# A change to a kernel

A Trainium2 kernel in raw Bass. Each change is traced through the code before it is run; then its result is given, and at the end why.

## The inputs

From the reference program:

~~~python
D_MODEL = 1024
BATCH = 1
SEQ = 512
DEPTH = 1
DEC_BATCH = 1
DEC_SEQ = 512
PAST_LEN = 128
GRID_W = 64
HA = 4
DK_A = 128
DV_A = 128
CONV_K = 5
CHUNK = 64
HB = 8
DH_B = 64
WIN_ROWS = 8
WIN_COLS = 16
N_EXPERTS = 16
EC_FACTOR = 2
D_EXPERT = 2048
RMS_EPS = 1e-6
N_MOD = 6
A_QKV_W = HA * DK_A * 2 + HA * DV_A
A_Z_W = HA * DV_A
A_W = HA * DV_A
B_W = HB * DH_B
IN_WIDTHS = (A_QKV_W, A_Z_W, 2 * HA, 2 * HA, B_W, B_W, B_W, D_MODEL, D_MODEL)
IN_WIDTH = sum(IN_WIDTHS)
kernel_name = "hybrid_deltanet_natten_ec_moe_encoder"
_drawn_inputs = setup_inputs
def setup_inputs(seed: int = 0) -> dict:
    key = jax.random.key(seed)
    ks = jax.random.split(key, 24)
    nrm = lambda k, shp, s: jax.random.normal(k, shp, jnp.float32) * s
    dt = jnp.exp(jax.random.uniform(ks[10], (DEPTH, 2, HA), jnp.float32,
                                    minval=float(np.log(1e-3)), maxval=float(np.log(1e-1))))
    return {
        "x_prompt": nrm(ks[0], (BATCH, SEQ, D_MODEL), 1.0),
        "x_sample": nrm(ks[1], (DEC_BATCH, DEC_SEQ, D_MODEL), 1.0),
        "c_prompt": nrm(ks[2], (BATCH, D_MODEL), 1.0),
        "c_sample": nrm(ks[3], (DEC_BATCH, D_MODEL), 1.0),
        "w_ada": nrm(ks[4], (DEPTH, D_MODEL, N_MOD * D_MODEL), D_MODEL ** -0.5),
        "b_ada": nrm(ks[5], (DEPTH, N_MOD * D_MODEL), 0.02),
        "norm1_g": 1.0 + nrm(ks[6], (DEPTH, D_MODEL), 0.02),
        "w_in": nrm(ks[7], (DEPTH, D_MODEL, IN_WIDTH), D_MODEL ** -0.5),
        "conv_w": nrm(ks[8], (DEPTH, CONV_K, A_QKV_W), CONV_K ** -0.5),
        "a_log": jnp.log(jax.random.uniform(ks[9], (DEPTH, 2, HA), jnp.float32, minval=1.0, maxval=16.0)),
        "dt_bias": dt + jnp.log(-jnp.expm1(-dt)),
        "gn_w": 1.0 + nrm(ks[11], (DEPTH, DV_A), 0.02),
        "rpb": nrm(ks[12], (DEPTH, HB, 2 * WIN_ROWS - 1, 2 * WIN_COLS - 1), 0.02),
        "w_oa": nrm(ks[13], (DEPTH, A_W, D_MODEL), A_W ** -0.5),
        "w_ob": nrm(ks[14], (DEPTH, B_W, D_MODEL), B_W ** -0.5),
        "w_out": nrm(ks[15], (DEPTH, D_MODEL, D_MODEL), D_MODEL ** -0.5),
        "norm2_g": 1.0 + nrm(ks[16], (DEPTH, D_MODEL), 0.02),
        "w_router": nrm(ks[17], (DEPTH, D_MODEL, N_EXPERTS), D_MODEL ** -0.5),
        "w_gate": nrm(ks[18], (DEPTH, N_EXPERTS, D_MODEL, D_EXPERT), D_MODEL ** -0.5),
        "w_up": nrm(ks[19], (DEPTH, N_EXPERTS, D_MODEL, D_EXPERT), D_MODEL ** -0.5),
        "w_down": nrm(ks[20], (DEPTH, N_EXPERTS, D_EXPERT, D_MODEL), D_EXPERT ** -0.5),
        "final_g": 1.0 + nrm(ks[21], (D_MODEL,), 0.02),
    }
def setup_inputs(seed=0):
    import zlib
    import numpy as np
    out = dict(_drawn_inputs(seed))
    spreads = {}
    factors = {'norm1_g': 3.298, 'gn_w': 4.468, 'rpb': 7.283, 'norm2_g': 2.814, 'final_g': 2.756}
    for name, (base, spread) in spreads.items():
        noise = np.random.default_rng([zlib.crc32(name.encode()), seed]).standard_normal(out[name].shape)
        drawn = base * np.exp(spread * noise) if base else spread * noise
        out[name] = __import__('jax').numpy.asarray(drawn.astype(out[name].dtype))
    for name, factor in factors.items():
        out[name] = (out[name] * factor).astype(out[name].dtype)
    return out
~~~

## The kernel

This version passes the check below. Parts that the changes do not touch are left out, as marked.

~~~python
from contextlib import ExitStack
import concourse.bass as bass
from concourse import mybir
F32 = mybir.dt.float32
F32R = mybir.dt.float32r
U32 = mybir.dt.uint32
ALU = mybir.AluOpType
ACT = mybir.ActivationFunctionType
AX_X = mybir.AxisListType.X
P = 128
D_MODEL = 1024
SEQ = 512
GROUPS = 2
TOK = GROUPS * SEQ
KD = D_MODEL // P
TPG = SEQ // P
# ... lines 17 to 22 left out
CHUNK = 64
NCHUNK = SEQ // CHUNK
HB = 8
DH = 64
PAIRS = HB * DH // P
# ... lines 28 to 44 left out
GATE_TILE = 3 * HB * DH // P
BETA, CUM, ECUM, BECUM, EREST, LOGD, ETOT = range(7)
NQ = 8
VB, VN1, VC = 0, 16, 24
VROWS = 40
# ... lines 50 to 60 left out
    def __init__(self, eng, sem, before=0):
        self.eng, self.sem, self.before, self.n = eng, sem, before, 0
# ... lines 63 to 70 left out
def bcast(ap, axis, n):
    ap = ap.unsqueeze(axis)
    shape = list(ap.shape)
    shape[axis] = n
    return ap.to_broadcast(shape)
# ... lines 76 to 82 left out
    m["ones"] = sb("ones", [P, P])
# ... lines 84 to 88 left out
    m["tab"] = sb("tab", [P, NQ, NT, 2 * HA])
# ... lines 90 to 96 left out
    first = {"levelmask": sb("levelmask", [P, 2, LEVELS, CHUNK]), "posmask": sb("posmask", [P, 2, CHUNK]),
             "uptoc": sb("uptoc", [P, 2, CHUNK]), "identc": sb("identc", [P, CHUNK]),
             "cqkv": sb("cqkv", [P, 2, 3, SEQ])}
# ... lines 100 to 106 left out
    both = first["cqkv"][:, :, :, :].rearrange("p i b c -> p (i b c)")
# ... lines 108 to 112 left out
    first["out_kept"] = [sem(f"out_kept{i}") for i in range(4)]
# ... lines 114 to 120 left out
A_TILES = 4 * HA
PROJ_TILES = A_TILES + GATE_TILE
# ... lines 123 to 139 left out
def phase_front(nc, a, m, ps, conv_dram, early_dram, mod_dram, first):
    NU = PROJ_TILES * GROUPS
# ... lines 142 to 148 left out
    with ExitStack() as ctx:
# ... lines 150 to 155 left out
        hT, hh, hl, tab = m["hT"], m["hh"], m["hl"], m["tab"]
# ... lines 157 to 160 left out
        rows = sb("rows", [VROWS, P])
# ... lines 162 to 190 left out
        half = sb("half", [P, 2, P])
# ... lines 192 to 227 left out
        out_kept = first["out_kept"]
# ... lines 229 to 257 left out
        with nc.Block() as block:
# ... lines 259 to 635 left out
            def _(dve):
# ... lines 637 to 685 left out
                def decay(part):
# ... lines 687 to 727 left out
                        sd.did(dve.tensor_scalar(first["posmask"][own, d, :], m["upto"][own, 1 - d, own], -BIG, BIG,
                                                 ALU.mult, ALU.add))
# ... lines 730 to 756 left out
                for u in range(NU):
# ... lines 758 to 765 left out
                    if u == 2 * A_TILES + 1:
# ... lines 767 to 771 left out
                        for part in range(2):
                            dve.wait_ge(ada_ps, KD * (part + 2))
                            dve.tensor_tensor(brow[:, part, :], ps[:, 5 + part, :], brow[:, part, :], ALU.add).then_inc(mod_done, 1)
# ... lines 775 to 784 left out
def load_gate(eng, a, first, tile):
    w = a["w_in"].rearrange("a (k p) n -> p (a k) n", p=P)
    eng.dma_start(first["wg"][tile % 2], w[:, :, OFF_GA + tile * P:OFF_GA + (tile + 1) * P]).then_inc(first["wg_in"][tile % 2], 16)
def phase_deltanet(nc, a, m, ps, conv_dram, early_dram, first):
# ... lines 789 to 794 stand in the diff
    HALVES = [slice(0, CHUNK), slice(CHUNK, P)]
    HW = TPG * CHUNK
    with ExitStack() as ctx:
# ... lines 798 to 803 left out
        vnew = [sb(f"vnew{d}", [P, TPG, P]) for d in range(2)]
        wT = [sb(f"wT{d}", [P, TPG, 2, CHUNK]) for d in range(2)]
        qn = sb("qn", [P, TPG, P])
        kn = sb("kn", [P, TPG, P])
        qnT = sb("qnT", [P, TPG, P])
        knT = sb("knT", [P, TPG, P])
        vb = [sb(f"vb{d}", [P, TPG, P]) for d in range(2)]
        spare = m["obT"][:, :, :].rearrange("p h t -> p (h t)")
        kbe = [spare[:, d * SEQ:(d + 1) * SEQ].rearrange("p (t c) -> p t c", t=TPG) for d in range(2)]
        kd = [spare[:, (2 + d) * SEQ:(3 + d) * SEQ].rearrange("p (t c) -> p t c", t=TPG) for d in range(2)]
        qe = [sb(f"qe{d}", [P, TPG, P]) for d in range(2)]
        qeT = [[sb(f"qeT{i}{d}", [P, TPG, P]) for d in range(2)] for i in range(2)]
        gsum = [sb(f"gsum{d}", [P, TPG, CHUNK]) for d in range(2)]
        dec = [sb(f"dec{d}", [P, TPG, CHUNK]) for d in range(2)]
        xb = [sb(f"xb{d}", [P, TPG, CHUNK]) for d in range(2)]
        xq = [[sb(f"xq{i}{d}", [P, 2, TPG, CHUNK]) for d in range(2)] for i in range(2)]
        inv = [sb(f"inv{d}", [P, 2, TPG, CHUNK]) for d in range(2)]
        state = [spare[:, 4 * SEQ + d * TOK:4 * SEQ + (d + 1) * TOK].rearrange("p (i c) -> p i c", i=NCHUNK) for d in range(2)]
# ... lines 822 to 828 left out
        tokv_ps = sem("tokv_ps")
        kn_done = sem("kn_done")
        qn_done = sem("qn_done")
        vb_done = sem("vb_done")
        gsum_done = sem("gsum_done")
        row_ps = sem("row_ps")
        diff_done = sem("diff_done")
        dec_done = sem("dec_done")
        chn_ps = sem("chn_ps")
        chn_sb = sem("chn_sb")
        gram_ps = sem("gram_ps")
        x_done = [sem(f"x_done{d}") for d in range(2)]
        qk_done = [sem(f"qk_done{d}") for d in range(2)]
        qe_done = sem("qe_done")
        qeT_ps = sem("qeT_ps")
        qeT_sb = sem("qeT_sb")
        xq_ps = [sem(f"xq_ps{d}") for d in range(2)]
        xq_sb = [sem(f"xq_sb{d}") for d in range(2)]
        part_done = [sem(f"part_done{d}") for d in range(2)]
        inv0_done = [sem(f"inv0_done{d}") for d in range(2)]
# ... lines 849 to 854 left out
        invT_ps = [sem(f"invT_ps{d}") for d in range(2)]
        invT_sb = [sem(f"invT_sb{d}") for d in range(2)]
        u_ps = [sem(f"u_ps{d}") for d in range(2)]
        u_sb = [sem(f"u_sb{d}") for d in range(2)]
        w_ps = [sem(f"w_ps{d}") for d in range(2)]
        w_sb = [sem(f"w_sb{d}") for d in range(2)]
        ws_ps = [sem(f"ws_ps{d}") for d in range(2)]
        vnew_done = [sem(f"vnew_done{d}") for d in range(2)]
        kv_ps = [sem(f"kv_ps{d}") for d in range(2)]
        state_done = [sem(f"state_done{d}") for d in range(2)]
        o_ps = sem("o_ps")
# ... lines 866 to 868 left out
        on_done = sem("on_done")
        oT_ps = sem("oT_ps")
        oa_done = sem("oa_done")
        def chunks(d):
            return range(NCHUNK) if d == 0 else range(NCHUNK - 1, -1, -1)
        def place(c):
            return c // 2, HALVES[c % 2]
        def head(n, d):
            return d * HA + n // GROUPS
        def tiles(n):
            return slice(n % GROUPS * TPG, n % GROUPS * TPG + TPG)
        def bank(i, lo=0):
            return ps[:, i, lo:lo + HW].rearrange("p (t c) -> p t c", t=TPG)
        with nc.Block() as block:
# ... lines 883 to 896 left out
            def _(pool):
# ... lines 898 to 905 left out
                def make_gsum(n):
                    if n >= 1:
                        pool.wait_ge(row_ps, 2 * n)
                    for d in range(2):
                        pool.tensor_tensor(gsum[d][:, :, :], bcast(uptoc[:, d, :], 1, TPG),
                                           bcast(tab[:, LOGD, tiles(n), head(n, d)], 2, CHUNK), ALU.mult).then_inc(gsum_done, 1)
                def make_qe(n):
                    pool.wait_ge(qn_done, n + 1)
                    if n >= 1:
                        pool.wait_ge(qeT_ps, 2 * n)
                    for d in range(2):
                        times(qe[d], qn, ECUM, n, d).then_inc(qe_done, 1)
                def make_kbe(n):
                    pool.wait_ge(kn_done, n + 1)
                    for d in range(2):
                        if n >= 1:
                            pool.wait_ge(w_ps[d], n)
                        times(kbe[d], kn, BECUM, n, d).then_inc(kbe_done, 1)
                def make_inv0(n, d, side):
                    i = n % 2
# ... lines 926 to 932 stand in the diff
                        src = xq[i][d][:, 0, :, :]
                    pool.tensor_tensor(inv[d][:, side, :, :], src, bcast(levelmask[:, (d + side) % 2, 0, :], 1, TPG),
                                       ALU.mult).then_inc(part_done[d], 1)
                    pool.wait_ge(part_done[d], 2 * n + side + 1)
                    pool.tensor_tensor(inv[d][:, side, :, :], bcast(identc[:, :], 1, TPG), inv[d][:, side, :, :],
                                       ALU.subtract).then_inc(inv0_done[d], 1)
                def make_ro(n):
                    pool.wait_ge(mso_done, n + 1)
                    if n >= 1:
                        pool.wait_ge(on_done, n)
# ... lines 943 to 947 left out
                    make_inv0(n, 1, 1)
                make_gsum(0)
                make_qe(0)
# ... lines 951 to 963 stand in the diff
            def _(pe):
                ident = m["ident"][:, :]
                def turn(dst, src, done):
                    for t in range(TPG):
                        mm = pe.transpose(ps[:, dst, t * P:(t + 1) * P], src[:, t, :], ident)
                    mm.then_inc(done, 1)
                def token_major(dst, n, b, done):
                    for t in range(TPG):
                        mm = pe.transpose(ps[:, dst, t * P:(t + 1) * P], cqkv[:, n % 2, b, t * P:(t + 1) * P], ident)
                    mm.then_inc(done, 1)
                def tok_k(n):
# ... lines 975 to 1002 stand in the diff
                        pe.wait_ge(u_sb[i], n)
                    pe.wait_ge((kn_done, qn_done)[i], n + 1)
                    turn(i, (kn, qn)[i], chn_ps)
                def gram(n, i):
                    if n >= 1:
                        pe.wait_ge(w_sb[i], 2 * n)
                    pe.wait_ge(chn_sb, 2 * n + 1 + i)
                    for t in range(TPG):
                        for half in HALVES:
                            mm = pe.matmul(ps[half, 4 + 2 * i, t * CHUNK:(t + 1) * CHUNK], (knT, qnT)[i][:, t, half], knT[:, t, half],
                                           start=True, stop=True)
                    mm.then_inc(gram_ps, 1)
                def qe_turn(n, d):
                    pe.wait_ge(chn_sb, 2 * n + 1 + d)
                    pe.wait_ge(qe_done, 2 * n + d + 1)
                    turn(d, qe[d], qeT_ps)
                def small_turns(dst, lo, src):
                    for t in range(TPG):
                        for half in HALVES:
                            mm = pe.matmul(ps[half, dst, lo + t * CHUNK:lo + (t + 1) * CHUNK], src[half, t, :], identc[half, :],
                                           start=True, stop=True)
                    return mm
                def xq_turn(n, d):
                    dst = (2, 4)[d]
                    if d == 0:
                        pe.wait_ge(vb_done, 2 * n + 2)
                    else:
                        pe.wait_ge(x_done[0], n + 1)
                    pe.wait_ge(x_done[d], n + 1)
                    small_turns(dst, 0, xb[d])
                    pe.wait_ge(qk_done[d], n + 1)
# ... lines 1034 to 1041 stand in the diff
                        for half in HALVES:
                            mm = pe.matmul(ps[half, d, t * CHUNK:(t + 1) * CHUNK], xq[n % 2][d][half, 0, t, :], inv[d][half, 0, t, :],
# ... lines 1044 to 1082 stand in the diff
                        pe.wait_ge(state_done[d], n * NC1 + i)
                        pe.matmul(ps[half, 5 + 2 * d, 0:P], wT[d][:, t, half.start // CHUNK, :], state[d][:, i, :],
                                  start=True, stop=True).then_inc(ws_ps[d], 1)
                def scan_kv(n, i):
                    for d in range(2):
                        t, half = place(chunks(d)[i])
                        if i == 0:
                            pe.wait_ge(kd_done, 2 * n + 2)
                            pe.wait_ge(u_sb[d], n + 1)
                            pe.wait_ge(w_sb[d], 2 * n + 2)
                        else:
                            pe.wait_ge(vnew_done[d], n * NC1 + i)
                        if i < NC1:
                            pe.matmul(ps[:, 5 + 2 * d, P:2 * P], kd[d][half, t, :], vnew[d][half, t, :],
# ... lines 1097 to 1102 stand in the diff
                    for d in range(2):
                        for c in (2 * t, 2 * t + 1):
                            if chunks(d)[0] != c:
                                half = place(c)[1]
                                pe.matmul(ps[half, 3, cols], qeT[n % 2][d][:, t, half], state[d][:, chunks(d).index(c), :],
                                          start=False, stop=False)
                    for half in HALVES:
                        mm = pe.matmul(ps[half, 3, cols], qkT[1][half, t, :], vnew[1][half, t, :], start=False, stop=True)
                    return mm
                tok_k(0)
                tok_q(0)
                rows(0)
                channels(0, 0)
                channels(0, 1)
                tok_v(0)
                gram(0, 0)
                gram(0, 1)
                qe_turn(0, 0)
                qe_turn(0, 1)
                xq_turn(0, 0)
                xq_turn(0, 1)
                for n in range(NU):
                    more = n + 1 < NU
                    for lv in range(LV):
# ... lines 1127 to 1191 stand in the diff
                        act.wait_ge(o_ps, n - 1)
                    act.activation(xq[n % 2][d][:, :, :, :].rearrange("p s t c -> p (s t c)"), ps[:, (2, 4)[d], :], ACT.Copy).then_inc(xq_sb[d], 1)
                def squares(n):
                    act.wait_ge(o_ps, n + 1)
                    for t in range(TPG):
                        if n * TPG + t:
                            act.wait_ge(osq_done, n * TPG + t)
# ... lines 1199 to 1235 stand in the diff
                def normalize(dst, b, src, n, done):
                    h = n // GROUPS
                    dve.tensor_tensor(dst[:, :, :], ps[:, src, :].rearrange("p (t c) -> p t c", t=TPG),
                                      bcast(rqk[:, h, b, tiles(n)], 2, P), ALU.mult).then_inc(done, 1)
                def make_kn(n):
                    dve.wait_ge(tokk_ps, n + 1)
                    if n >= 1:
                        dve.wait_ge(kd_done, 2 * n)
                        dve.wait_ge(kbe_done, 2 * n)
                        dve.wait_ge(chn_ps, 2 * n)
                    normalize(kn, 1, 2, n, kn_done)
                def make_qn(n):
                    dve.wait_ge(tokq_ps, n + 1)
                    if n >= 1:
# ... lines 1250 to 1271 stand in the diff
                    if n >= 1:
                        dve.wait_ge(upd_ps[d], n * LV)
                    for t in range(TPG):
                        tt = n % GROUPS * TPG + t
                        ins = dve.scalar_tensor_tensor(out=xb[d][:, t, :], in0=ps[:, 4, t * CHUNK:(t + 1) * CHUNK],
                                                       scalar=tab[:, BETA, tt, head(n, d):head(n, d) + 1], in1=dec[d][:, t, :],
                                                       op0=ALU.mult, op1=ALU.mult)
                    ins.then_inc(x_done[d], 1)
                def make_qk(n, d):
                    dve.wait_ge(gram_ps, 2 * n + 2)
                    dve.wait_ge(x_done[d], n + 1)
                    dve.tensor_tensor(dec[d][:, :, :], bank(6), dec[d][:, :, :], ALU.mult).then_inc(qk_done[d], 1)
                def mean_square(n):
                    dve.wait_ge(osq_done, (n + 1) * TPG)
                    if n >= 1:
                        dve.wait_ge(ro_done, n)
                    dve.tensor_scalar(mso[:, :], ssqo[:, :], 1.0 / DK, EPS, ALU.mult, ALU.add).then_inc(mso_done, 1)
                def normed_out(n):
                    dve.wait_ge(ro_done, n + 1)
                    if n >= 1:
                        dve.wait_ge(oT_ps, n)
                    dve.tensor_tensor(on[:, :, :], ps[:, 3, :].rearrange("p (t c) -> p t c", t=TPG), bcast(ro[:, :], 2, P),
                                      ALU.mult).then_inc(on_done, 1)
                def gated_out(n):
                    h, g = divmod(n, GROUPS)
                    dve.wait_ge(oT_ps, n + 1)
                    dve.wait_ge(first["cz_in"][n % 2], 16 * (n // 2 + 1))
# ... lines 1299 to 1371 stand in the diff
        nc.clear_and_free_semaphores(sems)
        nc.all_engine_barrier()
def phase_attention(nc, a, m, ps, early_dram, first, late):
    NW = PAIRS * GROUPS * 2 * TPG
# ... lines 1376 to 1381 left out
    KIND_OF = [0, 1, 1, 2]
    KIND_AT = [0, 256, 640]
# ... lines 1384 to 1648 left out
TURNS = [("u", 0), ("g", 1), ("u", 1), ("d", 0), ("g", 2), ("u", 2), ("d", 1), ("g", 3), ("u", 3), ("d", 2), ("g", 0), ("d", 3)]
TURNS_LAST = TURNS[:10] + TURNS[11:]
RAW_SLOTS = 8
def load_half(eng, a, raw, raw_in, e, kind, n, half, slot, ahead=0):
# ... lines 1653 to 1720 left out
        first = sb("first_token", [NR, 1])
# ... lines 1722 to 2090 left out
    at = {turn: 2 * i for i, turn in enumerate(TURNS)}
# ... lines 2092 to 2428 left out
def build(nc, a, y):
# ... lines 2430 to 2434 left out
    with ExitStack() as outer:
        ps = outer.enter_context(nc.psum_tensor("ps", [P, 8, 512], F32))
# ... lines 2437 to 2448 left out
        with ExitStack() as ctx:
# ... lines 2450 to 2456 left out
            m["hh"], m["hl"] = [ctx.enter_context(nc.sbuf_tensor(name, [P, KD, TOK], F32R)) for name in ("h_high", "h_low")]
# ... lines 2458 to 2488 left out
~~~

## The check

Each version is built for the chip and then run in the instruction-level simulator with its race detector on. The run must end, and the outputs must be finite and agree with the reference within bounds. A version can fail by a data race, a semaphore race, a deadlock, NaN or inf, wrong values, a read of memory that it has not written, or a refusal by the build. The simulator fills memory that was never written with NaN and refuses most reads of bytes that still belong to an earlier tile. The race detector takes semaphore waits and drains, with what follows from them, as order. Queue order serves between TensorE's matmuls and transposes, except in the row-tile case below; on another engine it does not order a compute instruction's write after an earlier compute instruction's read, whatever the distance. It also counts as data races, when nothing orders them, two engines on one PSUM bank and 32-partition quadrant, reads included; two matmuls from different row tiles of one tiling mode into one bank and quadrant; and two Pool instructions in which different Q7 cores both read or both write the same 16 partitions, the cores being counted from each operand's start partition. A wait on an engine's compute instruction covers its earlier compute instructions. Most reads of SBUF or PSUM bytes last written under another tensor's name are refused, padding included.

## Change 1, to the kernel above

~~~diff
--- before.py
+++ after.py
@@ -789,6 +789,7 @@
     NU = HA * GROUPS
     LV = LEVELS - 1
     NC1 = NCHUNK - 1
+    SPLIT = NCHUNK // 2
     tab, rqk = m["tab"], m["rqk"]
     levelmask, posmask, uptoc, identc = first["levelmask"], first["posmask"], first["uptoc"], first["identc"]
     cqkv, cz = first["cqkv"], first["cz"]
@@ -926,7 +927,7 @@
                     if side == 0:
                         pool.wait_ge(x_done[d], n + 1)
                         if n >= 1:
-                            pool.wait_ge(w_ps[d], n)
+                            pool.wait_ge(u_ps[d], n)
                         src = xb[d][:, :, :]
                     else:
                         pool.wait_ge(xq_sb[d], n + 1)
@@ -951,13 +952,14 @@
                 make_kbe(0)
                 late(0)
                 for n in range(NU):
+                    if n + 1 < NU:
+                        make_gsum(n + 1)
                     make_kd(n)
                     if n >= 1:
                         make_ro(n - 1)
                     if n + 1 < NU:
-                        make_gsum(n + 1)
+                        make_kbe(n + 1)
                         make_qe(n + 1)
-                        make_kbe(n + 1)
                         late(n + 1)
                 make_ro(NU - 1)
             @block.tensor
@@ -975,28 +977,32 @@
                     pe.wait_ge(first["cqkv_in"][n % 2], 16 * (n // 2 + 1))
                     if n >= 1:
                         pe.wait_ge(xq_sb[0], n)
+                    if n >= 1:
+                        pe.wait_ge(diff_done, 2 * TPG * n + TPG)
                     token_major(2, n, 1, tokk_ps)
                 def tok_q(n):
                     if n >= 2:
                         pe.wait_ge(on_done, n - 1)
+                    if n >= 1:
+                        pe.wait_ge(diff_done, 2 * TPG * (n + 1))
                     token_major(3, n, 0, tokq_ps)
                 def out_turn(n):
                     pe.wait_ge(on_done, n + 1)
-                    if n + 2 <= NU:
-                        pe.wait_ge(kn_done, min(n + 3, NU))
+                    pe.wait_ge(kn_done, min(n + 3, NU))
                     turn(2, on, oT_ps)
                 def rows(n):
                     pe.wait_ge(gsum_done, 2 * n + 2)
+                    if n >= 1:
+                        pe.wait_ge(qn_done, n)
+                    for d in range(2):
+                        for half in HALVES:
+                            mm = pe.matmul(ps[half, (5 if n == 0 else 2) + (2 if n == 0 else 1) * d, 0:HW], m["ones"][half, 0:CHUNK], gsum[d][half, :, :],
+                                           start=True, stop=True)
+                        mm.then_inc(row_ps, 1)
+                def tok_v(n):
                     pe.wait_ge(kn_done, n + 1)
-                    pe.wait_ge(qn_done, n + 1)
                     if n >= 2:
                         pe.wait_ge(oa_done, n - 1)
-                    for d in range(2):
-                        for half in HALVES:
-                            mm = pe.matmul(ps[half, 2 + d, 0:HW], m["ones"][half, 0:CHUNK], gsum[d][half, :, :], start=True, stop=True)
-                        mm.then_inc(row_ps, 1)
-                def tok_v(n):
-                    pe.wait_ge(diff_done, 2 * TPG * n + TPG)
                     token_major(2, n, 2, tokv_ps)
                 def channels(n, i):
                     if n >= 1:
@@ -1034,8 +1040,9 @@
                     small_turns(dst, HW, dec[d]).then_inc(xq_ps[d], 1)
                 def y(n, lv, d):
                     if lv == 0:
-                        pe.wait_ge(qeT_sb, 2 * n + 2)
-                        pe.wait_ge(inv0_done[d], 2 * n + 2)
+                        pe.wait_ge(qeT_sb, 2 * n + d + 1)
+                        pe.wait_ge(xq_sb[d], n + 1)
+                        pe.wait_ge(inv0_done[d], 2 * n + 1)
                     else:
                         pe.wait_ge(inv_done[d], n * LV + lv)
                     for t in range(TPG):
@@ -1044,39 +1051,37 @@
                                            start=True, stop=True)
                     mm.then_inc(y_ps[d], 1)
                     if lv > 0:
-                        small_turns(5 + 2 * d, 0, inv[d][:, 0, :, :]).then_inc(invT_ps[d], 1)
+                        small_turns(4 + 2 * d, 0, inv[d][:, 0, :, :]).then_inc(invT_ps[d], 1)
                 def upd(n, lv, d):
                     pe.wait_ge(y_sb[d], n * LV + lv + 1)
+                    if lv == 0:
+                        pe.wait_ge(inv0_done[d], 2 * n + 2)
                     if lv > 0:
                         pe.wait_ge(invT_sb[d], n * (LV - 1) + lv)
-                    elif d == 0:
-                        pe.wait_ge(xq_sb[1], n + 1)
-                    else:
-                        pe.wait_ge(qk_done[1], n + 1)
                     for t in range(TPG):
                         for half in HALVES:
                             cols = slice(t * CHUNK, (t + 1) * CHUNK)
                             if lv < LV - 1:
-                                mm = pe.matmul(ps[half, 4 + 2 * d, cols], inv[d][half, 1, t, :], xb[d][half, t, :], start=True, stop=True)
+                                mm = pe.matmul(ps[half, d, cols], inv[d][half, 1, t, :], xb[d][half, t, :], start=True, stop=True)
                             else:
-                                mm = pe.matmul(ps[half, 5 + 2 * d, cols], xb[d][half, t, :], inv[d][half, 1, t, :], start=True, stop=True)
+                                mm = pe.matmul(ps[half, d, cols], xb[d][half, t, :], inv[d][half, 1, t, :], start=True, stop=True)
                     mm.then_inc(upd_ps[d], 1)
                 def uw(n):
                     for d in range(2):
                         pe.wait_ge(inv_done[d], n * LV + LV)
-                        pe.wait_ge(vb_done, 2 * n + 2)
-                        for t in range(TPG):
-                            for half in HALVES:
-                                mm = pe.matmul(ps[half, d, t * P:(t + 1) * P], inv[d][half, 1, t, :], vb[d][half, t, :],
-                                               start=True, stop=True)
-                        mm.then_inc(u_ps[d], 1)
-                    for d in range(2):
                         pe.wait_ge(kbe_done, 2 * n + d + 1)
                         for t in range(TPG):
                             for i, half in enumerate(HALVES):
                                 mm = pe.matmul(ps[:, 4 + 2 * d + i, t * CHUNK:(t + 1) * CHUNK], kbe[d][half, t, :], inv[d][half, 1, t, :],
                                                start=True, stop=True)
                         mm.then_inc(w_ps[d], 1)
+                    for d in range(2):
+                        pe.wait_ge(vb_done, 2 * n + d + 1)
+                        for t in range(TPG):
+                            for half in HALVES:
+                                mm = pe.matmul(ps[half, d, t * P:(t + 1) * P], inv[d][half, 1, t, :], vb[d][half, t, :],
+                                               start=True, stop=True)
+                        mm.then_inc(u_ps[d], 1)
                 def scan_ws(n, i):
                     for d in range(2):
                         t, half = place(chunks(d)[i])
@@ -1097,6 +1102,10 @@
                                       start=True, stop=True).then_inc(kv_ps[d], 1)
                 def outputs(n, t):
                     qkT = [xq[n % 2][d][:, 1, :, :] for d in range(2)]
+                    if t == 0:
+                        pe.wait_ge(diff_done, 2 * TPG * min(n + 3, NU))
+                        if n >= 1:
+                            pe.wait_ge(on_done, n)
                     cols = slice(t * P, (t + 1) * P)
                     for half in HALVES:
                         pe.matmul(ps[half, 3, cols], qkT[0][half, t, :], vnew[0][half, t, :], start=True, stop=False)
@@ -1127,65 +1136,66 @@
                         for d in range(2):
                             y(n, lv, d)
                         if lv == 0 and more:
+                            rows(n + 1)
+                        if n >= 1 and SPLIT + lv < NCHUNK:
+                            scan_ws(n - 1, SPLIT + lv)
+                        if lv == LV - 2 and more:
                             tok_k(n + 1)
-                        if lv == 2 and more:
-                            tok_q(n + 1)
-                        if lv == 2 and n >= 1:
-                            out_turn(n - 1)
+                        if n >= 1 and lv == LV - 1:
+                            for t in range(TPG - 1):
+                                outputs(n - 1, t)
                         for d in range(2):
                             upd(n, lv, d)
-                        if lv == LV - 1 and more:
-                            rows(n + 1)
+                        if n >= 1 and SPLIT + lv < NCHUNK:
+                            scan_kv(n - 1, SPLIT + lv)
+                        if n >= 1 and lv == LV - 1:
+                            outputs(n - 1, TPG - 1).then_inc(o_ps, 1)
                     uw(n)
                     scan_kv(n, 0)
                     if more:
                         channels(n + 1, 0)
-                        channels(n + 1, 1)
-                    for i in range(1, NCHUNK):
+                    for i in range(1, SPLIT):
                         scan_ws(n, i)
                         if more:
                             if i == 1:
+                                tok_q(n + 1)
+                            if i == 2:
+                                gram(n + 1, 0)
+                            if i == 3:
                                 tok_v(n + 1)
-                            if i == 3:
-                                gram(n + 1, 0)
-                            if i == 4:
-                                qe_turn(n + 1, 0)
-                            if i == 6:
-                                xq_turn(n + 1, 0)
+                                gram(n + 1, 1)
                         scan_kv(n, i)
-                        if more:
-                            if i == 3:
-                                gram(n + 1, 1)
-                            if i == 4:
-                                qe_turn(n + 1, 1)
-                    if n >= 1:
-                        pe.wait_ge(on_done, n)
+                        if i == 1 and n >= 1:
+                            out_turn(n - 1)
+                        if i == 2 and more:
+                            channels(n + 1, 1)
                     if more:
-                        pe.wait_ge(diff_done, 2 * TPG * (n + 1) + 2 * TPG)
-                    for t in range(TPG):
-                        mm = outputs(n, t)
-                        if t == 1 and more:
-                            xq_turn(n + 1, 1)
-                    mm.then_inc(o_ps, 1)
+                        xq_turn(n + 1, 0)
+                        qe_turn(n + 1, 0)
+                        xq_turn(n + 1, 1)
+                        qe_turn(n + 1, 1)
+                for i in range(SPLIT, NCHUNK):
+                    scan_ws(NU - 1, i)
+                    scan_kv(NU - 1, i)
+                for t in range(TPG):
+                    mm = outputs(NU - 1, t)
+                mm.then_inc(o_ps, 1)
                 out_turn(NU - 1)
             @block.scalar
             def _(act):
-                def decay(n):
-                    for d in range(2):
-                        act.wait_ge(diff_done, 2 * TPG * n + TPG * (d + 1))
-                        act.activation(dec[d][:, :, :], dec[d][:, :, :], ACT.Exp, scale=-1.0).then_inc(dec_done, 1)
-                def channels(n):
-                    for i, dst in enumerate((knT, qnT)):
-                        act.wait_ge(chn_ps, 2 * n + i + 1)
-                        if n >= 1:
-                            act.wait_ge(gram_ps, 2 * n)
-                        act.activation(dst[:, :, :], ps[:, i, :], ACT.Copy).then_inc(chn_sb, 1)
-                def qe_turned(n):
-                    for d in range(2):
-                        act.wait_ge(qeT_ps, 2 * n + d + 1)
-                        if n >= 2:
-                            act.wait_ge(o_ps, n - 1)
-                        act.activation(qeT[n % 2][d][:, :, :], ps[:, d, :], ACT.Copy).then_inc(qeT_sb, 1)
+                def decay(n, d):
+                    act.wait_ge(diff_done, 2 * TPG * n + TPG * (d + 1))
+                    act.activation(dec[d][:, :, :], dec[d][:, :, :], ACT.Exp, scale=-1.0).then_inc(dec_done, 1)
+                def channels(n, i):
+                    act.wait_ge(chn_ps, 2 * n + i + 1)
+                    if n >= 1:
+                        act.wait_ge(gram_ps, 2 * n)
+                    act.activation((knT, qnT)[i][:, :, :], ps[:, i, :], ACT.Copy).then_inc(chn_sb, 1)
+                def qe_turned(n, d):
+                    act.wait_ge(qeT_ps, 2 * n + d + 1)
+                    if n >= 2:
+                        act.wait_ge(o_ps, n - 1)
+                    act.activation(qeT[n % 2][d][:, :, :], ps[:, d, :], ACT.Copy).then_inc(qeT_sb, 1)
                 def xq_turned(n, d):
                     act.wait_ge(xq_ps[d], n + 1)
                     if n >= 2:
@@ -1199,37 +1209,54 @@
                         if n >= 1:
                             act.wait_ge(mso_done, n)
                         act.activation(junk[:, :], ps[:, 3, t * P:(t + 1) * P], ACT.Square, accum_out=ssqo[:, t:t + 1]).then_inc(osq_done, 1)
-                decay(0)
-                channels(0)
-                qe_turned(0)
+                def make_vb(n):
+                    act.wait_ge(tokv_ps, n + 1)
+                    for d in range(2):
+                        if n >= 1:
+                            act.wait_ge(u_ps[d], n)
+                        for t in range(TPG):
+                            tt = n % GROUPS * TPG + t
+                            ins = act.activation(vb[d][:, t, :], ps[:, 2, t * P:(t + 1) * P], ACT.Copy,
+                                                 scale=tab[:, BETA, tt, head(n, d):head(n, d) + 1])
+                        ins.then_inc(vb_done, 1)
+                decay(0, 0)
+                decay(0, 1)
+                channels(0, 0)
+                channels(0, 1)
+                make_vb(0)
+                qe_turned(0, 0)
+                qe_turned(0, 1)
                 xq_turned(0, 0)
                 xq_turned(0, 1)
                 for n in range(NU):
                     more = n + 1 < NU
-                    if n >= 1:
-                        squares(n - 1)
                     for lv in range(1, LV):
                         for d in range(2):
                             act.wait_ge(invT_ps[d], n * (LV - 1) + lv)
-                            act.activation(inv[d][:, 1, :, :], bank(5 + 2 * d), ACT.Copy).then_inc(invT_sb[d], 1)
+                            act.activation(inv[d][:, 1, :, :], bank(4 + 2 * d), ACT.Copy).then_inc(invT_sb[d], 1)
+                        if lv < 3 and more:
+                            decay(n + 1, lv - 1)
+                    if n >= 1:
+                        squares(n - 1)
+                    for d in range(2):
+                        act.wait_ge(w_ps[d], n + 1)
+                        if n == 0 and d == 0:
+                            for i in range(4):
+                                act.wait_ge(first["out_kept"][i], 16 * GROUPS * PROJ_TILES // 4)
+                        for i in range(2):
+                            act.activation(wT[d][:, :, i, :], bank(4 + 2 * d + i), ACT.Copy).then_inc(w_sb[d], 1)
                     for d in range(2):
                         act.wait_ge(u_ps[d], n + 1)
                         if n >= 1:
                             act.wait_ge(o_ps, n)
-                        elif d == 0:
-                            for i in range(4):
-                                act.wait_ge(first["out_kept"][i], 16 * GROUPS * PROJ_TILES // 4)
                         act.activation(vnew[d][:, :, :], ps[:, d, :], ACT.Copy).then_inc(u_sb[d], 1)
-                    for d in range(2):
-                        act.wait_ge(w_ps[d], n + 1)
-                        for i in range(2):
-                            act.activation(wT[d][:, :, i, :], bank(4 + 2 * d + i), ACT.Copy).then_inc(w_sb[d], 1)
                     if more:
-                        decay(n + 1)
-                        channels(n + 1)
-                        qe_turned(n + 1)
-                        xq_turned(n + 1, 0)
-                        xq_turned(n + 1, 1)
+                        channels(n + 1, 0)
+                        channels(n + 1, 1)
+                        make_vb(n + 1)
+                        for d in range(2):
+                            xq_turned(n + 1, d)
+                            qe_turned(n + 1, d)
                 squares(NU - 1)
             @block.vector
             def _(dve):
@@ -1250,22 +1277,15 @@
                         dve.wait_ge(qe_done, 2 * n)
                         dve.wait_ge(chn_ps, 2 * n)
                     normalize(qn, 0, 3, n, qn_done)
-                def make_vb(n, d):
-                    dve.wait_ge(tokv_ps, n + 1)
+                def differences(n, d):
+                    dve.wait_ge(row_ps, 2 * n + d + 1)
                     if n >= 1:
-                        dve.wait_ge(u_ps[d], n)
-                    dve.tensor_tensor(vb[d][:, :, :], ps[:, 2, :].rearrange("p (t c) -> p t c", t=TPG),
-                                      bcast(tab[:, BETA, tiles(n), head(n, d)], 2, P), ALU.mult).then_inc(vb_done, 1)
-                def differences(n):
-                    for d in range(2):
-                        dve.wait_ge(row_ps, 2 * n + d + 1)
-                        if n >= 1:
-                            dve.wait_ge(xq_ps[d], n)
-                        for t in range(TPG):
-                            tt = n % GROUPS * TPG + t
-                            dve.scalar_tensor_tensor(out=dec[d][:, t, :], in0=ps[:, 2 + d, t * CHUNK:(t + 1) * CHUNK],
-                                                     scalar=tab[:, CUM, tt, head(n, d):head(n, d) + 1], in1=posmask[:, d, :],
-                                                     op0=ALU.subtract, op1=ALU.add).then_inc(diff_done, 1)
+                        dve.wait_ge(xq_ps[d], n)
+                    for t in range(TPG):
+                        tt = n % GROUPS * TPG + t
+                        dve.scalar_tensor_tensor(out=dec[d][:, t, :], in0=ps[:, (5 if n == 0 else 2) + (2 if n == 0 else 1) * d, t * CHUNK:(t + 1) * CHUNK],
+                                                 scalar=tab[:, CUM, tt, head(n, d):head(n, d) + 1], in1=posmask[:, d, :],
+                                                 op0=ALU.subtract, op1=ALU.add).then_inc(diff_done, 1)
                 def make_x(n, d):
                     dve.wait_ge(gram_ps, 2 * n + 1)
                     dve.wait_ge(dec_done, 2 * n + d + 1)
@@ -1299,73 +1319,77 @@
                     dve.scalar_tensor_tensor(out=m["oaT"][:, h, g * SEQ:(g + 1) * SEQ], in0=ps[:, 2, :],
                                              scalar=m["convT"][:, 60:61], in1=cz[:, n % 2, :],
                                              op0=ALU.mult, op1=ALU.mult).then_inc(oa_done, 1)
+                def scan_vnew(n, i):
+                    for d in range(2):
+                        t, half = place(chunks(d)[i])
+                        dve.wait_ge(ws_ps[d], n * NC1 + i)
+                        dve.tensor_tensor(vnew[d][half, t, :], vnew[d][half, t, :], ps[half, 5 + 2 * d, 0:P],
+                                          ALU.subtract).then_inc(vnew_done[d], 1)
+                def scan_state(n, i):
+                    for d in range(2):
+                        c = chunks(d)[i]
+                        dve.wait_ge(kv_ps[d], n * NC1 + i + 1)
+                        kv = ps[:, 5 + 2 * d, P:2 * P]
+                        if i == 0:
+                            dve.tensor_copy(state[d][:, 1, :], kv).then_inc(state_done[d], 1)
+                        else:
+                            tt = n % GROUPS * TPG + c // 2
+                            dve.scalar_tensor_tensor(out=state[d][:, i + 1, :], in0=state[d][:, i, :],
+                                                     scalar=tab[:, ETOT + c % 2, tt, head(n, d):head(n, d) + 1], in1=kv,
+                                                     op0=ALU.mult, op1=ALU.add).then_inc(state_done[d], 1)
                 make_kn(0)
                 make_qn(0)
-                differences(0)
-                make_vb(0, 0)
-                make_vb(0, 1)
+                differences(0, 0)
+                differences(0, 1)
                 for d in range(2):
                     make_x(0, d)
                     make_qk(0, d)
                 for n in range(NU):
                     more = n + 1 < NU
                     for lv in range(LV):
+                        i = SPLIT + lv
                         for d in range(2):
                             dve.wait_ge(y_ps[d], n * LV + lv + 1)
                             if lv == 0:
-                                dve.wait_ge(inv0_done[d], 2 * n + 2)
+                                dve.wait_ge(inv0_done[d], 2 * n + 1)
                                 dve.wait_ge(xq_ps[d], n + 1)
                             dve.tensor_tensor(xb[d][:, :, :], bank(d), bcast(levelmask[:, d, lv + 1, :], 1, TPG),
                                               ALU.mult).then_inc(y_sb[d], 1)
+                        if n >= 1 and i < NCHUNK:
+                            scan_vnew(n - 1, i)
                         for d in range(2):
                             dve.wait_ge(upd_ps[d], n * LV + lv + 1)
                             side = 0 if lv < LV - 1 else 1
-                            dve.tensor_tensor(inv[d][:, side, :, :], inv[d][:, side, :, :], bank(4 + 2 * d + side),
+                            dve.tensor_tensor(inv[d][:, side, :, :], inv[d][:, side, :, :], bank(d),
                                               ALU.subtract).then_inc(inv_done[d], 1)
-                        if lv == 0 and n >= 1:
-                            mean_square(n - 1)
-                        if lv == 1:
-                            if n >= 1:
-                                normed_out(n - 1)
-                            if more:
-                                make_kn(n + 1)
-                        if lv == 3:
-                            if more:
-                                make_qn(n + 1)
-                            if n >= 1:
-                                gated_out(n - 1)
+                        if n >= 1 and i < NC1:
+                            scan_state(n - 1, i)
+                        if lv < 2 and more:
+                            differences(n + 1, lv)
+                        if lv == LV - 2 and more:
+                            make_kn(n + 1)
+                    scan_state(n, 0)
+                    if n >= 1:
+                        mean_square(n - 1)
+                    for i in range(1, SPLIT):
+                        scan_vnew(n, i)
+                        if i == 1 and n >= 1:
+                            normed_out(n - 1)
+                        scan_state(n, i)
+                        if i == 1 and more:
+                            make_qn(n + 1)
+                        if i == 2 and n >= 1:
+                            gated_out(n - 1)
+                        if i == 2 and more:
+                            make_x(n + 1, 0)
                     if more:
-                        differences(n + 1)
-                    for i in range(NCHUNK):
-                        for d in range(2):
-                            t, half = place(chunks(d)[i])
-                            if i > 0:
-                                dve.wait_ge(ws_ps[d], n * NC1 + i)
-                                dve.tensor_tensor(vnew[d][half, t, :], vnew[d][half, t, :], ps[half, 5 + 2 * d, 0:P],
-                                                  ALU.subtract).then_inc(vnew_done[d], 1)
-                        for d in range(2):
-                            c = chunks(d)[i]
-                            if i < NC1:
-                                dve.wait_ge(kv_ps[d], n * NC1 + i + 1)
-                                kv = ps[:, 5 + 2 * d, P:2 * P]
-                                if i == 0:
-                                    dve.tensor_copy(state[d][:, 1, :], kv).then_inc(state_done[d], 1)
-                                else:
-                                    tt = n % GROUPS * TPG + c // 2
-                                    dve.scalar_tensor_tensor(out=state[d][:, i + 1, :], in0=state[d][:, i, :],
-                                                             scalar=tab[:, ETOT + c % 2, tt, head(n, d):head(n, d) + 1], in1=kv,
-                                                             op0=ALU.mult, op1=ALU.add).then_inc(state_done[d], 1)
-                        if more:
-                            if i in (1, 2):
-                                make_vb(n + 1, i - 1)
-                            if i == 4:
-                                make_x(n + 1, 0)
-                            if i == 5:
-                                make_qk(n + 1, 0)
-                            if i == 6:
-                                make_x(n + 1, 1)
-                    if more:
+                        make_qk(n + 1, 0)
+                        make_x(n + 1, 1)
                         make_qk(n + 1, 1)
+                for i in range(SPLIT, NCHUNK):
+                    scan_vnew(NU - 1, i)
+                    if i < NC1:
+                        scan_state(NU - 1, i)
                 mean_square(NU - 1)
                 normed_out(NU - 1)
                 gated_out(NU - 1)
~~~

### Trace

1. The hunks, in order.
   - `SPLIT = NCHUNK // 2` = 4. NU = 8, NC1 = 7. LEVELS stands in a left-out line; halving a 64 chunk suggests 6, so LV = 5. The new code needs four levels with `SPLIT + lv < NCHUNK`, so LV of at least 4.
   - Pool: inv0 side 0 waits on `u_ps`; `make_gsum(n+1)` moves before `make_kd(n)`, and kbe before qe.
   - PE helpers: `tok_k` and `tok_q` wait on `diff_done`. `rows` uses banks 5/7 at n=0, else 2/3. `tok_v` loses its diff wait. invT moves to bank 4+2d, upd to bank d. `uw` does w before u. `outputs` gains waits at t=0.
   - PE loop: scan steps 4..7 and `outputs` of n-1 run inside the levels of n.
   - ACT: per-d helpers, and `make_vb` moves here from DVE.
   - DVE: the scan is split into `scan_vnew` and `scan_state`, and the order changes.

2. Pool, side 0. inv[d] is last read by `uw`, whose final group is now u. Is the wait enough? `pe` issues w and then u, and u_ps[d] is incremented by the last u matmul of d, so it covers w of both d. Side 1 follows side 0 on Pool. The wait matches the new order.

3. Pool order. `rows(n+1)` at lv 0 needs `gsum_done`. The gsum overwrite waits `row_ps` ≥ 2(n+1), which is rows(n). kd(n) must not overwrite kd while scan_kv(n-1,4..6) still reads it; `make_kd`'s waits are in a left-out line. If they count `kv_ps`, the step-6 read ends in PE at lv 2, before `make_kn(n+1)` needs `kd_done` at lv 3. That wait remains unseen.

4. Bank 2 in trip n.
   - xq_turn(n,0) is copied out by ACT, and `y` waits `xq_sb[d], n + 1` before rows(n+1) writes.
   - DVE differences read it; tok_k waits `diff_done` ≥ 8(n+1)+4, which is d=0 finished.
   - make_kn reads it; out_turn(n-1) waits `kn_done` ≥ min(n+2, 8).
   - gated_out(n-1) reads it; tok_v(n+1) waits `oa_done` ≥ n.
   - ACT make_vb reads it; xq_turn(n+1,0) waits `vb_done` ≥ 2n+4.
   - At n=0 there is no out_turn, and `kn_done` ≥ 2 guards tok_v(1). For the tail, out_turn(7) waits on_done 8, on DVE after gated_out(6).
   Every handover carries a wait.

5. Bank 3. rows(n+1) d=1 waits `qn_done` ≥ n+1, so the tok_q(n) data is read. outputs(n-1,0) waits diff_done 8·min(n+2,8): at n=1 that is 24, both directions of head 2, which DVE makes at lv 0 and 1. Then come squares and normed_out. tok_q(n+1) waits `on_done` ≥ n. The last outputs(7) waits 64 and on_done 7, both reached in trip 7. Each output group opens with `start=True` and ends inside its own call, so clearing the bank's has_written bits harms no open group.

6. Banks 0/1. Does upd overwrite y while DVE still reads? upd waits `y_sb`, incremented by the DVE read of bank(d). The next y waits `inv_done`, incremented by the second read. y at lv 0 follows qe_turn: `qeT_sb` ≥ 2n+d+1, and ACT does d=0 before d=1, so the shared count is sound. u follows `inv_done`, channels follows `u_sb`, and qe_turn follows `chn_sb`.

7. Banks 4/6. The first small_turns (lv 1) come after y(n,0,1) has waited `xq_sb[1]`, so the xq data in bank 4 is out. Bank 6 gram data is read by make_qk, and xq_turn(n,1) waits `qk_done[1]`. Later rounds pass through `invT_sb` and `inv_done`. In uw, row tile 0 writes all quadrants of bank 4, where row tile 64 wrote before; the invT_sb, upd and inv_done chain separates them by semaphores, so queue order across row tiles is not relied on.

8. Banks 5/7. rows(0) is read by differences(0), which gates dec, x and everything after. scan(n-1,4..7) runs at lv 0..3 of n. scan_ws waits state_done and scan_kv waits vnew_done, so each DVE read of the bank precedes the next write. scan_kv(n-1,7) waits vnew_done 7n though it issues no matmul, so the last DVE read ends before w(n). scan_kv(n,0) waits `w_sb` 2n+2.

9. Counts across the split. ws_ps and vnew_done increment for i=1..7, kv_ps and state_done for i=0..6: seven per head. Trip n covers i=0..3, trip n+1 covers 4..7, and the tail after n=7 covers 4..7. Lifetimes: state slot 1 of head n is written after kv_ps 7n+1, behind outputs(n-1) on PE. vnew waits `o_ps` ≥ n. wT waits w_ps, behind scan_ws(n-1,7). xq/qeT slot n%2 waits o_ps n-1, which is outputs(n-2). DVE's read of state[i] after its own write is ordered through state_done, ws_ps, vnew_done and kv_ps.

10. inv0 and upd. y at lv 0 reads side 0 and waits 2n+1; upd reads side 1 and waits 2n+2. DVE overwrites xb after inv0_done 2n+1, when Pool has read it, and xq_ps, when PE has. Pool's side 1 reads xq, not xb.

11. Does any order cycle?
   - Trip n, i=1: DVE scan_vnew needs scan_ws, issued before tok_q. tok_q needs normed_out, which needs ro; that Pool step needs mean_square, already issued. No dependence on scan_kv(n,1).
   - i=2: gram(n+1,0) needs ACT channels 0 only, and make_x follows scan_state. gated_out needs out_turn, issued at i=1.
   - i=3: ACT channels 1 precedes make_vb; PE channels(n+1,1) precedes tok_v.
   - PE and ACT both take xq0, qe0, xq1, qe1, and Pool makes qe before late.
   - ACT decay(n+1,0) at lv 1 needs differences issued at DVE lv 0.
   - make_kn at DVE lv 3 needs tok_k, which PE issues after y at lv 3.
   All proceed; the prologue order agrees likewise.

12. `make_vb` on ACT: PSUM in, SBUF out, with a [P,1] per-partition scale. The Trainium skill's ScalarE page gives scale as an immediate or per-partition pointer, so the operand is legal. It overwrites vb[d] after `u_ps[d]` ≥ n. Removing vb from DVE loses only tokv_ps and u_ps, both repeated here.

13. `out_kept` moves: at n=0, d=0 it now stands before the first wT copy, which precedes the vnew copy on ACT. Both first writes stay behind it.

14. Weighing: no printed line shows an unordered pair, a cycle or a wrong count. The riskiest new access is the scan and outputs of n-1 sharing banks 5/7 and 3 with trip n's work; `pe.wait_ge(vnew_done[d], n * NC1 + i)` and the t=0 waits in `outputs` close it. What remains is the unseen wait in `make_kd`. The forecast is a pass.

Verdict before the run: it passes the check (chance of passing: 82 in 100).

### Result

The version passed the check. It also gave the right result on a Trainium2 chip.

## Why change 1 passed

A near version failed with a data race:

~~~text
PsumBankConflict: PSUM bank conflict (core 0): DVE READ(ps) and the earlier PE WRITE(ps) both use PSUM bank 7, partitions 0-31, and nothing orders them: the earlier instruction is PE instruction #1614 and engine DVE is only synchronized with PE instructions through #1613.
Prior Instruction I-3558 :  PE Matmult out=[dt.float32@ps_set+3840:[[4096, 64], [1, 256]]] in=[dt.float32@gsum1_set:[[256, 64], [1, 256]], dt.float32@ones_set:[[128, 64], [1, 64]]] start_tensor_calc=True stop_tensor_calc=True tile_size=(64, 64) tile_position=(0, 0) 
[cut]
~~~

From that version to this one (the hunks that bear on the fault; 15 others are left out):

~~~diff
--- before.py
+++ after.py
@@ -995,5 +997,5 @@
                     for d in range(2):
                         for half in HALVES:
-                            mm = pe.matmul(ps[half, 7 if n == 0 else 3, d * HW:(d + 1) * HW], m["ones"][half, 0:CHUNK], gsum[d][half, :, :],
+                            mm = pe.matmul(ps[half, (5 if n == 0 else 2) + (2 if n == 0 else 1) * d, 0:HW], m["ones"][half, 0:CHUNK], gsum[d][half, :, :],
                                            start=True, stop=True)
                         mm.then_inc(row_ps, 1)
@@ -1291,6 +1284,5 @@
                     for t in range(TPG):
                         tt = n % GROUPS * TPG + t
-                        at = d * HW + t * CHUNK
-                        dve.scalar_tensor_tensor(out=dec[d][:, t, :], in0=ps[:, 7 if n == 0 else 3, at:at + CHUNK],
+                        dve.scalar_tensor_tensor(out=dec[d][:, t, :], in0=ps[:, (5 if n == 0 else 2) + (2 if n == 0 else 1) * d, t * CHUNK:(t + 1) * CHUNK],
                                                  scalar=tab[:, CUM, tt, head(n, d):head(n, d) + 1], in1=posmask[:, d, :],
                                                  op0=ALU.subtract, op1=ALU.add).then_inc(diff_done, 1)
~~~

The easy break is `rows`, where `row_ps` is raised once per direction and `differences(n, d)` waits for `row_ps` only up to `2 * n + d + 1`. DVE may therefore read direction 0 while PE writes direction 1. The change keeps the directions in separate PSUM banks: `(5 if n == 0 else 2) + (2 if n == 0 else 1) * d`, so banks 5/7 at n=0 and 2/3 later, with the DVE read using the same expression.

The near version put both directions in one bank, `7 if n == 0 else 3`, at columns `d * HW`. The message's PE write is `ps_set+3840`: 3840 = 7·512 + 256, so bank 7, columns 256 to 511, from `gsum1`. That is direction 1 of `rows(0)`. DVE is synchronised only through #1613, likely the last matmul of direction 0, while the write is #1614; the DVE read is likely `differences(0, 0)`. The columns are disjoint.

The deciding rule, in the check's text, the message and the Trainium skill's PSUM page, is bank and quadrant, not address: two engines there need an order. The skill says such a collision on the chip raises an error and can return wrong data; the near version on a chip is not run.

The trace in hindsight. The outcome was right, but no step closes the risk that the near version shows. Steps 1 and 8 note banks 5/7 and that "rows(0) is read by differences(0)"; none asks whether DVE reads direction 0 while PE writes direction 1.

Step 5: "both directions of head 2" is false: n=2 is head 1, group 0 (`n // GROUPS`). Step 9 makes the same slip in "seven per head": seven is the count per `n`, which is one head and one group. Step 5: "both reached in trip 7" is false for 64: `differences(n + 1, lv)` for n+1=7 is issued in trip 6; only on_done 7 falls in trip 7.

Step 11: "needs ACT channels 0 only" leaves out that `gram` also waits `w_sb[i], 2 * n`; for `gram(n + 1, 0)` that is the count that `scan_kv(n, 0)` has already waited for on PE, so the argument stands.

Step 1 guessed LEVELS, and step 3 rested on the left-out waits of `make_kd`; the pass shows no fault there in the simulator.

To carry over. When a change moves PSUM regions that one engine fills in parts with a semaphore raise per part, check that a part being read and a part still being written lie in different banks or quadrants; disjoint columns are not enough.
